# A change to a kernel

A Trainium2 kernel in Tile for eight cores. Each change is traced through the code before it is run; then its result is given, and at the end why.

## The inputs

From the reference program:

~~~python
D_MODEL = 1024
BATCH = 1
SEQ = 512
DEPTH = 2
D_MIX = D_MODEL
D_CONV = D_MIX // 2
CONV_WIDTH = 31
CONV_PAD = CONV_WIDTH // 2
HEAD_DIM = 64
N_Q_HEADS = (D_MIX - D_CONV) // HEAD_DIM
N_KV_HEADS = 2
GQA_GROUP = N_Q_HEADS // N_KV_HEADS
D_ATTN = N_Q_HEADS * HEAD_DIM
D_KV = N_KV_HEADS * HEAD_DIM
D_IN = 2 * D_CONV + D_ATTN + 2 * D_KV
WINDOW = 128
BLOCK = 128
D_FF = 2816
EPS = 1e-6
kernel_name = "hybrid_conformer_conv_swa_alibi_macaron"
_drawn_inputs = setup_float32
def setup_float32(seed: int = 0) -> dict:
    key = jax.random.key(0)
    ks = jax.random.split(key, 24)
    f32 = jnp.float32
    def nrm(k, shape, scale):
        return jax.random.normal(k, shape, f32) * scale
    def gain(k, shape):
        return 1.0 + 0.02 * jax.random.normal(k, shape, f32)
    return {
        "x": jax.random.normal(ks[0], (BATCH, SEQ, D_MODEL), f32),
        "ffn1_norm": gain(ks[1], (DEPTH, D_MODEL)),
        "ffn1_w_gate": nrm(ks[2], (DEPTH, D_MODEL, D_FF), D_MODEL ** -0.5),
        "ffn1_w_up": nrm(ks[3], (DEPTH, D_MODEL, D_FF), D_MODEL ** -0.5),
        "ffn1_w_down": nrm(ks[4], (DEPTH, D_FF, D_MODEL), D_FF ** -0.5),
        "mix_norm": gain(ks[5], (DEPTH, D_MODEL)),
        "w_in": nrm(ks[6], (DEPTH, D_MODEL, D_IN), D_MODEL ** -0.5),
        "conv_w": nrm(ks[7], (DEPTH, CONV_WIDTH, D_CONV), CONV_WIDTH ** -0.5),
        "conv_b": nrm(ks[8], (DEPTH, D_CONV), 0.01),
        "conv_ln_g": gain(ks[9], (DEPTH, D_CONV)),
        "conv_ln_b": nrm(ks[10], (DEPTH, D_CONV), 0.01),
        "attn_sink": nrm(ks[11], (DEPTH, N_Q_HEADS), 0.5),
        "out_norm_conv": gain(ks[12], (DEPTH, D_CONV)),
        "out_norm_attn": gain(ks[13], (DEPTH, D_ATTN)),
        "w_out": nrm(ks[14], (DEPTH, D_MIX, D_MODEL), D_MIX ** -0.5),
        "ffn2_norm": gain(ks[15], (DEPTH, D_MODEL)),
        "ffn2_w_gate": nrm(ks[16], (DEPTH, D_MODEL, D_FF), D_MODEL ** -0.5),
        "ffn2_w_up": nrm(ks[17], (DEPTH, D_MODEL, D_FF), D_MODEL ** -0.5),
        "ffn2_w_down": nrm(ks[18], (DEPTH, D_FF, D_MODEL), D_FF ** -0.5),
        "final_norm": gain(ks[19], (D_MODEL,)),
    }
def setup_float32(seed=0):
    import zlib
    import numpy as np
    out = dict(_drawn_inputs(seed))
    spreads = {}
    factors = {'ffn1_norm': 4.496,
     'conv_b': 3.895,
     'conv_ln_g': 12.707,
     'conv_ln_b': 27.69,
     'out_norm_conv': 18.704,
     'out_norm_attn': 16.702,
     'ffn2_norm': 7.03,
     'final_norm': 8.002}
    for name, (base, spread) in spreads.items():
        noise = np.random.default_rng([zlib.crc32(name.encode()), seed]).standard_normal(out[name].shape)
        drawn = base * np.exp(spread * noise) if base else spread * noise
        out[name] = __import__('jax').numpy.asarray(drawn.astype(out[name].dtype))
    for name, factor in factors.items():
        out[name] = (out[name] * factor).astype(out[name].dtype)
    return out
def setup_inputs():
    return {k: jnp.asarray(v).astype(jnp.bfloat16) for k, v in setup_float32(0).items()}
~~~

## The kernel

This version passes the check below. Parts that the changes do not touch are left out, as marked.

~~~python
import concourse.bass as bass
from concourse import mybir
BF = mybir.dt.bfloat16
F32 = mybir.dt.float32
I32 = mybir.dt.int32
ALU = mybir.AluOpType
ACTF = mybir.ActivationFunctionType
AX = mybir.AxisListType
D = 1024
SEQ = 512
NL = 2
C = 128
NC = 4
FF = 352
MT = [(0, 128), (128, 128), (256, 96)]
EPS = 1e-6
ALL = ("core_a", "core_b", "hbm")
def input_shard_spec():
    return {
        "ffn1_w_gate": (None, None, ALL),
        "ffn1_w_up": (None, None, ALL),
        "ffn1_w_down": (None, ALL, None),
# ... lines 23 to 37 left out
    def __init__(self):
        self.t = None
class Plan:
    def __init__(self):
        self.free = {}
        self.dma = 0.0
        self.recent = []
        self.begin = 1.6
        self.units = list(range(8))
        self.live = []
        self.now = 0.0
        self.seq = 0
    def find(self, k):
        return self.units[0] if self.units else None
    def grab(self, k):
        return self.units.pop(0)
    def give(self, key):
        self.units.append(key)
    def spawn(self, gen, prio, t=None):
        self.seq += 1
        item = [self.now if t is None else t, prio, self.seq, gen, None, None]
        self.live.append(item)
        self.step(item)
    def step(self, item, value=None):
        keep = self.now
        self.now = item[0]
        try:
            item[4] = item[3].send(value)
        except StopIteration:
            self.live.remove(item)
        self.now = keep
# ... lines 69 to 83 left out
    def keep_warm(self, t):
        f = self.free.get("PE", self.begin)
        n = int((t - f - 0.15) / FILL)
        if n <= 0 or not self.units:
            return
        for _ in range(n):
            self.filler(self.units[0])
        self.recent.append((f, f + n * FILL))
    def run(self):
        while self.live:
            best = None
            for item in self.live:
                t = self.start(item)
                if t is None:
                    continue
                key = (t if item[4][0] == "E" else t - 1e-3, item[1], item[2])
                if best is None or key < best[0]:
                    best = (key, item, t)
            assert best is not None, [i[4] for i in self.live]
            t0 = best[2]
            pick = best
            for item in self.live:
                t = self.start(item)
                if t is not None and item[4][0] == "E" and best[1][4][0] == "E" and item[4][1] == best[1][4][1] and t <= t0 + 0.1:
                    key = (item[1], t, item[2])
                    if key < (pick[1][1], pick[2], pick[1][2]):
                        pick = (None, item, t)
            item, t = pick[1], pick[2]
            value = None
            kind, a, b = item[4]
            if kind == "E" and a == "PE":
                self.keep_warm(t)
                busy = sum(min(y, t) - max(x, t - 3.4) for x, y in self.recent if y > t - 3.4)
                if busy < 1.25:
                    b = b * 1.55
                self.recent = [r for r in self.recent if r[1] > t - 3.4] + [(t, t + b)]
            if kind == "E":
                self.free[a] = t + b
                item[0] = t + b
                item[5] = a
            elif kind == "A":
                value = self.grab(a)
                item[0] = t
                item[5] = None
            else:
                item[0] = t
                if kind == "W":
                    item[5] = None
            self.step(item, value)
def PE(us):
    return ("E", "PE", us)
def DV(cols, k=0.00104):
    return ("E", "V", 0.065 + cols * k)
def AC(cols):
    return ("E", "A", 0.09 + cols * 0.00084)
def PL(cols):
    return ("E", "P", 0.36 + cols * 0.15)
def wait(ev):
    return ("W", ev, None)
def take(res):
    return ("A", res, None)
MM = 0.068
FILL = 0.22
PRIO = {k: 10 + i for i, k in enumerate(("1_0_01", "1_0_2", "1_0_3", "2_0_0", "2_0_1", "1_1_01", "2_0_23", "1_1_2", "1_1_3",
                                         "2_1_0", "2_1_1", "2_1_2", "2_1_3"))}
BUFS = {"hT": 3, "rb": 4, "gsc": 3, "fth": 3, "guq": 3, "cv": 3, "mx": 3, "pbx": 2}
ALIAS = {"srow": "row", "lnrow": "row", "ssr": "row", "sq0": "of", "junk": "of"}
SIZE = {"row": 2048, "of": 2048, "pbx": 4096, "hT": 1536, "gsc": 2048, "rr": 2048, "t1": 2048, "t2": 1024, "xsend": 512,
        "sq": 512, "xsf": 512}
class Kernel:
    def __init__(self, tc, ins, outs, pool, work, psum):
        self.tc, self.nc, self.ins, self.out = tc, tc.nc, ins, outs[0]
        self.pool, self.work, self.psum = pool, work, psum
        self.sem_i = 0
        self.loads = []
        self.held = []
        self.banks = [psum.tile([128, 512], F32, name=f"bank{i}", tag=f"bank{i}", bufs=1) for i in range(8)]
        self.plan = Plan()
        self.plan.filler = self.filler
    def rsq(self, t):
        self.nc.gpsimd.tensor_tensor(t, t, self.mhalf[:t.shape[0], :].to_broadcast(list(t.shape)), ALU.pow)
    def filler(self, key):
        self.nc.tensor.matmul(self.banks[key][:, 0:384], self.warm[:, 0:128], self.warm[:], start=True, stop=True)
    def P(self, shape, dt, name):
        return self.pool.tile(shape, dt, name=name)
    def W(self, shape, dt, tag, bufs=None):
# ... lines 170 to 177 left out
        t = self.work.tile([128, full // size], dt, name=name, tag=tag, bufs=bufs or BUFS.get(tag, 2))
# ... lines 179 to 183 left out
        return t
    def pget(self, shape, dt):
        n = 1
        for d in shape[1:]:
            n *= d
        size = n * (2 if dt == BF else 4)
        key = yield ("A", None, None)
        t = self.banks[key][:, 0:(size + 3) // 4]
        t = t[:shape[0]]
        if dt == BF:
            t = t.bitcast(BF)
        if len(shape) == 3:
            t = t.rearrange("p (a b) -> p a b", a=shape[1])
        self.held.append((t, key))
        return t
    def drop(self, t):
        for i, (o, key) in enumerate(self.held):
            if o is t:
                del self.held[i]
                self.plan.give(key)
                return
        raise KeyError
    def send(self, out_ap, in_ap, dur, ev=None, **kw):
        yield ("E", "P", 0.05)
        s = self.cc.sems[self.sem_i]
        self.sem_i += 1
        inc = self.cc.remote_dma_broadcast_einops(out_ap, in_ap, remote_sem=s, **kw)
        self.cc.wait_inc(s, inc, acquire=[out_ap])
        p = self.plan
        p.dma = max(p.dma, p.now + 0.5) + dur
        if ev is not None:
            ev.t = p.dma + 0.3
    def load(self, out, in_):
        i = self.nc.sync.dma_start(out=out, in_=in_)
        if len(self.loads) >= self.lag:
            self.tc.add_manual_dep(i.ins, self.loads[-self.lag].ins.name, mybir.DependencyInfo(mybir.DependencyClass.Sync, mybir.DependencyReason.DATA), reason="pace")
        self.loads.append(i)
    def load_ffn(self, l, n, first=False):
        nc, ins = self.nc, self.ins
# ... lines 223 to 247 left out
    def load_mix(self, l):
        nc, ins, pid = self.nc, self.ins, self.pid
        if l == 0:
            win = self.P([128, 8, 320], BF, f"win_{l}")
            wo = self.P([128, 8, 128], BF, f"wo_{l}")
        else:
            win, wo = self.wm[0]
        w = ins["w_in"][l].rearrange("(k p) c -> p k c", p=128)
        kv = self.kv
        offs = [pid * 64, pid * 64 + 512, pid * 64 + 1024, kv * 64 + 1536, kv * 64 + 1664]
        for i, o in enumerate(offs):
            self.load(win[:, :, i * 64:(i + 1) * 64], w[:, :, bass.ds(o, 64)])
        v = ins["w_out"][l].rearrange("(a r p) c -> a p r c", a=2, p=64)
        self.load(wo[0:64], v[0])
        self.load(wo[64:128], v[1])
        return win, wo
    def setup(self):
        nc, ins, pid = self.nc, self.ins, self.pid
        self.warm = self.P([128, 384], BF, "warm")
        nc.vector.memset(self.warm[:], 0.0)
        self.identf = self.P([128, 128], F32, "identf")
        di = self.P([128, 128], I32, "identi")
        nc.gpsimd.iota(di[:], pattern=[[-1, 128]], base=0, channel_multiplier=1)
        nc.vector.tensor_scalar(self.identf[:], di[:], 0, None, ALU.is_equal)
        self.ident = self.P([128, 128], BF, "ident")
        nc.vector.tensor_copy(self.ident[:], self.identf[:])
        self.ident4 = self.P([128, 128], BF, "ident4")
        nc.vector.tensor_scalar(self.ident4[:], self.identf[:], 4.0, None, ALU.mult)
        self.mhalf = self.P([128, 1], F32, "mhalf")
        nc.vector.memset(self.mhalf[:], -0.5)
# ... lines 278 to 283 left out
        self.onesh = self.P([9, 64], F32, "onesh")
        nc.vector.memset(self.onesh[:], 1.0 / 512)
        self.ysel = self.P([17, 2, 128], F32, "ysel")
        alt = self.W([17, 2], I32, "alt", 1)
        nc.gpsimd.iota(alt[:], pattern=[[1, 2]], base=0, channel_multiplier=1)
        row = self.W([17, 2], I32, "rowi", 1)
        nc.gpsimd.iota(row[:], pattern=[[0, 2]], base=0, channel_multiplier=1)
        alt2 = self.W([17, 2], I32, "alt2", 1)
        nc.vector.tensor_scalar(alt2[:], alt[:], 1, None, ALU.bitwise_and)
        alt3 = self.W([17, 2], F32, "alt3", 1)
        nc.vector.tensor_copy(alt3[:], alt2[:])
        low = self.W([17, 2], F32, "low", 1)
        nc.vector.tensor_scalar(low[:], row[:], 16, -1.0 / 512, ALU.is_lt, ALU.mult)
        nc.vector.tensor_mul(alt3[:], alt3[:], low[:])
        nc.vector.tensor_scalar(self.ysel[:], alt3[:].unsqueeze(2).to_broadcast([17, 2, 128]), 1.0 / 512, None, ALU.add)
        self.sel2b = self.P([128, 2], BF, "sel2b")
        nc.vector.memset(self.sel2b[:], 0.0)
        nc.vector.memset(self.sel2b[0:64, 0:1], 1.0)
        nc.vector.memset(self.sel2b[64:128, 1:2], 1.0)
        self.sel16 = self.P([128, 16], BF, "sel16")
        with nc.allow_low_precision("selector of ones and zeros"):
            nc.vector.tensor_reduce(self.sel16[:], self.identf[:].rearrange("q (r p) -> q p r", p=16), AX.X, ALU.add)
        self.stack = self.P([128, 64], F32, "stack")
        nc.vector.tensor_add(self.stack[:], self.identf[:, 0:64], self.identf[:, 64:128])
        self.h2 = self.P([128, 544], BF, "h2")
        nc.vector.memset(self.h2[:], 0.0)
        self.par = self.P([16, 128], BF, "par")
        nc.vector.memset(self.par[:], 0.0)
        self.cw = self.P([16, NL, 2, 64], BF, "cw")
        nc.vector.memset(self.cw[:], 0.0)
    def load_params(self):
        nc, ins, pid = self.nc, self.ins, self.pid
        par = self.par
        for i, (src, lo, n) in enumerate(((ins["mix_norm"], 0, 128), (ins["ffn2_norm"], 0, 128),
                                          (ins["ffn1_norm"][:, bass.ds(pid * 128, 128)], 0, 128), (ins["conv_b"], 0, 64),
                                          (ins["conv_ln_g"], 0, 64), (ins["conv_ln_b"], 0, 64),
                                          (ins["out_norm_conv"], 0, 64), (ins["out_norm_attn"], 64, 64))):
            nc.sync.dma_start(out=par[2 * i:2 * i + 2, lo:lo + n], in_=src[:, :])
        nc.sync.dma_start(out=self.cw[:, :, 0, :], in_=ins["conv_w"][:, 0:16].rearrange("l i c -> i l c"))
        nc.sync.dma_start(out=self.cw[0:15, :, 1, :], in_=ins["conv_w"][:, 16:31].rearrange("l i c -> i l c"))
        self.skb = self.P([128, 2], BF, "skb")
        nc.sync.dma_start(out=self.skb[:], in_=ins["attn_sink"].rearrange("l o -> (o l)").partition_broadcast(128))
        self.gfin = self.P([128, D], BF, "gfin")
    def setup2(self):
        nc, pid = self.nc, self.pid
        yield ("E", "P", 2.6)
        nc.gpsimd.memset(self.stA[:], D * EPS)
        nc.gpsimd.memset(self.stB[:], D * EPS)
        nc.gpsimd.memset(self.lnst[:, 0, :], 0.0)
        nc.gpsimd.memset(self.lnst[:, 1, :], 512 * EPS)
        nc.gpsimd.memset(self.yst[:], 512 * EPS)
        spare = self.spare
        di = spare[:, 0:768].bitcast(I32)
        yield ("E", "P", 0.5)
        nc.gpsimd.iota(di, pattern=[[-1, 384]], base=128, channel_multiplier=1)
        df = spare[:, 768:1536].bitcast(F32)
        yield DV(384)
        nc.vector.tensor_copy(df, di)
        ab = spare[:, 1536:2304].bitcast(F32)
        yield DV(384)
        nc.vector.scalar_tensor_tensor(ab, df, -1.0, df, ALU.mult, ALU.max)
        sl8 = self.P([128, 8], F32, "sl8")
        yield DV(64)
        for h in range(8):
            nc.vector.memset(sl8[:, h:h + 1], -(2.0 ** (-(h + 1))))
        slope = self.P([128, 1], F32, "slope")
        yield DV(384)
        nc.vector.tensor_copy(slope[:], sl8[:, bass.ds(pid, 1)])
        yield DV(384)
        nc.vector.tensor_scalar(df, ab, 128.5, -1e30, ALU.is_gt, ALU.mult)
        self.bias = self.P([128, 384], BF, "bias")
        yield DV(384)
        nc.vector.scalar_tensor_tensor(self.bias[:], ab, slope[:], df, ALU.mult, ALU.add)
        self.cd = []
        pars = self.P([128, 16], F32, "pars")
        p = (yield from self.pget([128, 16], BF))
        yield PE(0.1)
        nc.tensor.transpose(p, self.par[:], self.ident[0:16, 0:16])
        yield DV(16)
        nc.vector.tensor_copy(pars[:], p)
        yield DV(4)
        nc.vector.tensor_scalar(pars[:, 8:12], pars[:, 8:12], 0.5, None, ALU.mult)
        self.drop(p)
        self.g_mix, self.g_f2, self.g_f1, self.cb, self.lng, self.lnb, self.onc, self.ona = [pars[:, 2 * i:2 * i + 2] for i in range(8)]
        self.sink = self.P([128, 2], F32, "sink")
        yield DV(2)
        nc.vector.tensor_copy(self.sink[:], self.skb[:])
        for l in range(NL):
            pt = (yield from self.pget([128, 16], BF))
            yield PE(0.1)
            nc.tensor.transpose(pt, self.cw[:, l].rearrange("i a c -> i (a c)"), self.ident[0:16, 0:16])
            wt = self.P([128, 16], F32, f"cwt{l}")
            yield DV(16)
            nc.vector.tensor_scalar(wt[:], pt, 0.5, None, ALU.mult)
            self.drop(pt)
            cd = self.P([128, 16, 64], BF, f"cd{l}")
            yield ("E", "P", 1.9)
            nc.gpsimd.tensor_tensor(cd[:], self.stack[:].unsqueeze(1).to_broadcast([128, 16, 64]),
                                    wt[:].unsqueeze(2).to_broadcast([128, 16, 64]), ALU.mult)
            self.cd.append(cd)
    def rms_col(self, p, n, tag):
        v = self.W([128, n], F32, f"{tag}{n}", 4)
        yield DV(n)
        self.nc.vector.tensor_copy(v, p)
        self.drop(p)
        yield PL(n)
        self.rsq(v)
        return v
    def bcast(self, out, y, n=128):
        self.nc.tensor.matmul(out, y.to_broadcast([128, n]), self.identf[:], start=True, stop=True)
    def rms(self, st, g, ev, out, cols):
        nc = self.nc
        t0, n = g
        k = n // C
        yield wait(ev)
        out[3].t = self.plan.now
        p = (yield from self.pget([128, k], F32))
        yield PE(0.15 * k)
        for i in range(k):
            nc.tensor.matmul(p[:, i:i + 1], st[:, t0 + i * C:t0 + (i + 1) * C], self.onesd[:, 0:1], start=True, stop=True)
        y = (yield from self.rms_col(p, k, "rm"))
        out[1] = y
        out[4].t = self.plan.now
        b = (yield from self.pget([128, n], F32))
        yield PE(0.25 * k)
        for i in range(k):
            self.bcast(b[:, i * C:(i + 1) * C], y[:, i:i + 1])
        rb = self.W([128, n], F32, "rb")
        yield AC(n)
        nc.scalar.copy(rb, b)
        self.drop(b)
        out[0] = rb
        out[2].t = self.plan.now
    def rms_task(self, st, g, ev, prio, cols=False):
        out = [None, None, Event(), Event(), Event()]
        self.plan.spawn(self.rms(st, g, ev, out, cols), prio)
        return out
    def start_loads(self):
        nc, ins, pid = self.nc, self.ins, self.pid
        x = ins["x"][0]
        g8 = self.P([8, 128], BF, "g8")
# ... lines 425 to 427 left out
        xt = [wd[:, 0, :], wd[:, 1, :], wd[:, 2, :], wg[:].rearrange("p a b -> p (a b)")[:, 0:D]]
        def lx(t, eng):
            eng.dma_start(out=xt[t], in_=x[t * 128:(t + 1) * 128])
        def lp(i, eng):
            eng.dma_start(out=parts[i][0], in_=parts[i][1])
# ... lines 433 to 444 left out
        xo = self.spare[:, 2304:2816].rearrange("p (t f) -> p t f", t=NC)
        nc.sync.dma_start(out=xo, in_=x[:, bass.ds(pid * 128, 128)].rearrange("(t p) f -> p t f", p=128))
        return xt, g8, xo, w
    def start_x(self, t, xt, ev):
        nc = self.nc
        yield wait(ev)
        if t == 0:
            p = (yield from self.pget([128, 8], BF))
            yield PE(0.1)
            nc.tensor.transpose(p, self.g8[:], self.ident[0:8, 0:8])
            self.g8c = self.P([128, 8], F32, "g8c")
            yield DV(8)
            nc.vector.tensor_copy(self.g8c[:], p)
            self.drop(p)
            self.ss = self.P([128, NC], F32, "ss")
        sq = self.W([128, D], BF, "sq0", 2)
        yield AC(1024)
        nc.scalar.activation(sq, xt[t], ACTF.Square, scale=1.0 / 32, accum_out=self.ss[:, t:t + 1])
        p = (yield from self.pget([128, 8, 128], BF))
        yield PE(0.8)
        for k in range(8):
            nc.tensor.transpose(p[:, k, :], xt[t][:, k * 128:(k + 1) * 128], self.ident[:])
        yield DV(1024)
        nc.vector.tensor_tensor(self.xgS[t // 2][:, :, (t % 2) * C:(t % 2) * C + C], p[:],
                                self.g8c[:].unsqueeze(2).to_broadcast([128, 8, 128]), ALU.mult)
        self.drop(p)
    def start_r(self, t0, k, out):
        nc = self.nc
        v = self.W([128, k], F32, f"ss1{k}", 2)
        yield DV(k)
        nc.vector.tensor_scalar(v, self.ss[:, t0:t0 + k], EPS, None, ALU.add)
        yield PL(k)
        self.rsq(v)
        b = (yield from self.pget([128, k * C], F32))
        yield PE(0.25 * k)
        for i in range(k):
            nc.tensor.matmul(b[:, i * C:(i + 1) * C], v[:, i:i + 1].to_broadcast([128, 128]), self.identf[:], start=True, stop=True)
        rb = self.W([128, k * C], F32, "rb")
        yield AC(k * C)
        nc.scalar.copy(rb, b)
        self.drop(b)
        out[0] = rb
    def pr(self, bufs, g):
        t0, n = g
        return bufs[t0 // 256][:, :, t0 % 256:t0 % 256 + n]
    def evict(self, p, hT, m, M, n, rb, ev, left, done):
        nc = self.nc
        yield wait(ev)
        gs = self.W([128, 2, n], F32, "gsc")
        yield DV(2 * n)
        rb = rb[0]
        nc.vector.tensor_tensor(gs[:M], p[:M], rb[:M].unsqueeze(1).to_broadcast([M, 2, n]), ALU.mult)
        self.drop(p)
        th = self.W([128, n], F32, "fth")
        yield AC(n)
# ... lines 500 to 503 left out
        yield DV(n)
        nc.vector.scalar_tensor_tensor(hT[:M, m, :], th[:M], 1.0, q[:M], ALU.add, ALU.mult)
        left.append(m)
        if len(left) == 3:
            done.t = self.plan.now
    def ffn(self, w, xgs, g, ready, rout, pe, k_outer, prio, arrive, last):
        nc = self.nc
        wg, wu, wd = w
        n = g[1]
        yield wait(ready)
        yield wait(pe)
        xg = self.pr(xgs, g)
        hT = self.W([128, 3, n], BF, "hT")
        left, done = [], Event()
        if k_outer:
            ps = []
            for _ in MT:
                ps.append((yield from self.pget([128, 2, n], F32)))
            for k in range(8):
                yield PE(6 * MM * n / 128)
                for m, (o, M) in enumerate(MT):
                    for j, ww in enumerate((wg, wu)):
                        nc.tensor.matmul(ps[m][:M, j, :], ww[:, k, o:o + M], xg[:, k, :], start=k == 0 and j == 0, stop=k == 7,
                                         skip_group_check=True)
            for m, (o, M) in enumerate(MT):
                self.plan.spawn(self.evict(ps[m], hT, m, M, n, rout, rout[2], left, done), prio)
        else:
            for m, (o, M) in enumerate(MT):
                p = (yield from self.pget([128, 2, n], F32))
                for j, ww in enumerate((wg, wu)):
                    yield PE(8 * MM * n / 128)
                    for k in range(8):
                        nc.tensor.matmul(p[:M, j, :], ww[:, k, o:o + M], xg[:, k, :], start=k == 0, stop=k == 7)
                self.plan.spawn(self.evict(p, hT, m, M, n, rout, rout[2], left, done), prio)
        if xgs is self.xgS and g[0] == 3 * C:
            self.w2[0] = self.load_ffn(0, 2)
        self.pe_turn()
        yield wait(done)
        if last:
            yield from self.last_down(wd, hT, g, arrive)
# ... lines 544 to 546 left out
        state = []
        out = Event()
        def ev(oo, p):
            if oo % 2 == 0 or n == 256:
                yield AC(512)
                nc.scalar.copy(pb[:, per * oo:per * oo + per, :], p[:])
            else:
                yield DV(256)
                nc.vector.tensor_copy(pb[:, 4:6, :], p[:, 0:2])
                yield AC(256)
                nc.scalar.copy(pb[:, 6:8, :], p[:, 2:4])
            self.drop(p)
            state.append(oo)
            if len(state) == 8 // per:
                out.t = self.plan.now
        for oo in range(8 // per):
            p = (yield from self.pget([128, per, n], F32))
            for i in range(per):
                o = per * oo + i
                yield PE(3 * MM * n / 128)
                for m, (_, M) in enumerate(MT):
                    nc.tensor.matmul(p[:, i, :], wd[:M, m, o * 128:(o + 1) * 128], hT[:M, m, :], start=m == 0, stop=m == 2)
            self.plan.spawn(ev(oo, p), prio)
        yield wait(out)
        yield from self.send(self.pr(self.R, g), pb, 0.73 * n / 128, arrive, rearrange="R p S f -> S p R f")
    def pe_turn(self):
        self.turn.t = self.plan.now
    def reduce(self, g, ev):
        nc = self.nc
        t0, n = g
        yield wait(ev)
        R, x = self.pr(self.R, g), self.x[:, t0:t0 + n]
        t1 = self.W([128, 4, n], BF, "t1")
# ... lines 580 to 587 left out
        yield DV(n)
        nc.vector.scalar_tensor_tensor(x, t3, 0.25, x, ALU.mult, ALU.add)
    def gather(self, g, gain, l, xgs, st, ev, evs, prio):
        nc = self.nc
# ... lines 592 to 595 left out
        def stat():
            yield AC(n)
            nc.scalar.activation(sq, x, ACTF.Square)
            p = (yield from self.pget([1, n], F32))
            yield PE(MM * n / 128 + 0.05)
            nc.tensor.matmul(p, self.ones[:], sq, start=True, stop=True)
            sr = self.W([1, n], F32, "srow")
            yield AC(n)
            nc.scalar.copy(sr, p)
            self.drop(p)
            yield from self.send(st[0:8, t0:t0 + n], sr, 0.03, evs, repeat="R p f -> S (R p) f")
        yield AC(n)
        nc.scalar.activation(xs, x, ACTF.Copy, scale=gain[:, l:l + 1])
        self.plan.spawn(stat(), prio)
        yield from self.send(self.pr(xgs, g), xs, 0.73 * n / 128, ev, repeat="R p f -> S p R f")
    def win(self, l, g, ev, rout, done, prio):
        nc = self.nc
        t0, n = g
        k2 = n // C
        yield wait(ev)
        yield wait(rout[3])
        win, xg = self.wm[l][0], self.pr(self.xgA, g)
        sl = slice(t0, t0 + n)
# ... lines 619 to 625 left out
        for i in range(k2):
            for k in range(8):
                nc.tensor.matmul(v[:, i, :], xg[:, k, i * C:(i + 1) * C], win[:, k, 256:320], start=k == 0, stop=k == 7)
        yield wait(rout[2])
        rb = rout[0]
        gt = self.W([64, n], F32, "gt")
# ... lines 632 to 642 left out
        self.drop(p)
        yield wait(rout[4])
        y = rout[1]
        for i in range(k2):
# ... lines 647 to 650 left out
    def win_gate(self, l, g, gt, ar, done, prio):
        nc = self.nc
        t0, n = g
        yield AC(n)
        nc.scalar.activation(gt, gt, ACTF.Tanh, scale=0.5)
        z = 1 if t0 == 0 else 0
        yield ("E", "V", 0.02)
        yield DV(n)
        nc.vector.scalar_tensor_tensor(self.h2[0:64, 15 + t0:15 + t0 + n], gt, 1.0, ar, ALU.add, ALU.mult)
        yield DV(n)
        nc.vector.scalar_tensor_tensor(self.h2[64:128, t0 - 1 + z:t0 - 1 + n], gt[:, z:], 1.0, ar[:, z:], ALU.add, ALU.mult)
        done[0].t = self.plan.now
    def conv(self, l, g, ev, arrive):
        nc = self.nc
        t0, n = g
        yield wait(ev)
        p = (yield from self.pget([64, n], F32))
        cd = self.cd[l]
# ... lines 669 to 689 left out
    def attn(self, l, b, yt, ysq, off, ev, done):
# ... lines 691 to 693 left out
        bo = (lo - (b - 1)) * C
        yield wait(ev)
        s = (yield from self.pget([128, 384], F32))
        yield PE(2 * MM * n / 128)
# ... lines 698 to 735 left out
        yield AC(C)
        nc.scalar.activation(yt[64:128, off:off + C], po[64:128], ACTF.Copy, scale=self.ona[64:128, l:l + 1])
        yield AC(C)
        nc.scalar.activation(ysq[64:128, off:off + C], po[64:128], ACTF.Square)
        self.drop(po)
        done.t = self.plan.now
    def conv2(self, l, g, yt, ysq, ev, attn_done, arrY, arrS, prio):
        nc = self.nc
        t0, n = g
        k = n // C
        st = self.lnst
        yield wait(ev)
        q = (yield from self.pget([128, 2, k], F32))
        yield PE(0.3 * k)
        for a in range(2):
            for i in range(k):
                nc.tensor.matmul(q[:, a, i:i + 1], st[:, a, t0 + i * C:t0 + (i + 1) * C], self.onesh[:, 0:1], start=True, stop=True)
        m = self.W([128, 2, k], F32, f"lnm{k}")
        yield DV(2)
        nc.vector.tensor_copy(m, q)
        self.drop(q)
        m2 = self.W([128, k], F32, f"lnm2{k}")
        yield DV(2)
# ... lines 759 to 762 left out
        yield DV(1)
        nc.vector.tensor_scalar(ve, ve, EPS, None, ALU.max)
        yield PL(k)
        self.rsq(ve)
        pm = (yield from self.pget([64, n], F32))
        yield PE(0.25 * k)
        for i in range(k):
# ... lines 770 to 772 left out
        nc.vector.tensor_sub(z1, self.cv[t0], pm)
        self.drop(pm)
        pr = (yield from self.pget([64, n], F32))
        yield PE(0.25 * k)
        for i in range(k):
            self.bcast(pr[:, i * C:(i + 1) * C], ve[:, i:i + 1], 64)
        yield DV(n)
        nc.vector.tensor_mul(z1, z1, pr)
        self.drop(pr)
        th = self.W([64, n], F32, "lth")
        yield AC(n)
        nc.scalar.activation(th, z1, ACTF.Tanh, scale=self.lng[0:64, l:l + 1], bias=self.lnb[0:64, l:l + 1])
        zz = self.W([64, n], F32, "zz")
        yield DV(n)
        nc.vector.tensor_scalar(zz, z1, self.lng[0:64, l:l + 1], self.lnb[0:64, l:l + 1], ALU.mult, ALU.add)
        yield DV(n)
        nc.vector.scalar_tensor_tensor(th, th, 1.0, zz, ALU.add, ALU.mult)
        for a in attn_done:
            yield wait(a)
        def stat():
            yield AC(n)
            nc.scalar.activation(ysq[0:64, :], th, ACTF.Square)
            s = (yield from self.pget([2, n], F32))
            yield PE(MM * n / 128 + 0.05)
            nc.tensor.matmul(s, self.sel2b[:], ysq, start=True, stop=True)
            sr = self.W([2, n], F32, "ssr")
            yield AC(n)
            nc.scalar.copy(sr, s)
            self.drop(s)
            yield from self.send(self.yst[0:16, t0:t0 + n], sr, 0.03, arrS, repeat="R p f -> S (R p) f")
        self.plan.spawn(stat(), prio)
        yield DV(n)
        nc.vector.tensor_scalar(yt[0:64, :], th, self.onc[0:64, l:l + 1], None, ALU.mult)
        yield from self.send(self.pr(self.Y, g), yt, 0.73 * n / 128, arrY, repeat="R p f -> S p R f")
    def wout(self, l, g, arrY, arrS, ev, evs, prio, last):
        nc = self.nc
        t0, n = g
        k = n // C
        wo, Y, st = self.wm[l][1], self.pr(self.Y, g), self.yst
        rr = self.W([128, 2, n], F32, "rr")
        rdone, rnear = Event(), Event()
        def scales():
            yield wait(arrS)
            p = (yield from self.pget([128, 2, k], F32))
            yield PE(0.15 * k)
            for i in range(k):
                nc.tensor.matmul(p[:, :, i], st[:, t0 + i * C:t0 + (i + 1) * C], self.ysel[:, :, 0], start=True, stop=True)
            rnear.t = self.plan.now
            y = self.W([128, 2, k], F32, f"ry{k}")
            yield DV(2)
            nc.vector.tensor_copy(y, p)
            self.drop(p)
            yield PL(2 * k)
            self.rsq(y.rearrange("p a k -> p (a k)"))
            b = (yield from self.pget([128, 2, n], F32))
            yield PE(0.5 * k)
            for a in range(2):
# ... lines 830 to 832 left out
            nc.scalar.copy(rr, b)
            self.drop(b)
            rdone.t = self.plan.now
        self.plan.spawn(scales(), prio)
        yield wait(arrY)
        yield wait(rnear)
        pw = (yield from self.pget([128, 2, 256], F32))
        pv = (yield from self.pget([128, 2, 256], F32))
        po, pa = pw[:, 0, :n], pv[:, 0, :n]
        yield PE(12 * MM * n / 128)
        for r in range(8):
            nc.tensor.matmul(po, wo[0:64, r, :], Y[0:64, r, :], start=r == 0, stop=r == 7, skip_group_check=True)
            nc.tensor.matmul(pa, wo[64:128, r, :], Y[64:128, r, :], start=r == 0, stop=r == 7, skip_group_check=True)
        yield wait(rdone)
        t = self.W([128, n], F32, "wo1")
        yield DV(n)
        nc.vector.tensor_mul(t, po, rr[:, 0, :])
        self.drop(pw)
        t2 = self.W([128, n], F32, "wo2")
        yield DV(n)
        nc.vector.tensor_mul(t2, pa, rr[:, 1, :])
        self.drop(pv)
        x = self.x[:, t0:t0 + n]
        yield DV(n)
# ... lines 857 to 859 left out
        if last:
            self.plan.spawn(self.last_x(g), prio + 5)
        yield from self.gather(g, self.g_f2, l, self.xgB, self.stB, ev, evs, prio)
    def last_down(self, wd, hT, g, arrive):
        nc = self.nc
# ... lines 865 to 867 left out
        for f in range(2):
            p = (yield from self.pget([128, 512], F32))
            yield PE(12 * MM)
            for m, (_, M) in enumerate(MT):
                nc.tensor.matmul(p[:], hT[:M, m, :], wd[:M, m, f * 512:(f + 1) * 512], start=m == 0, stop=m == 2)
            parts.append(p)
        yield AC(512)
        nc.scalar.copy(pb[:, 0:512], parts[0][:])
        self.drop(parts[0])
        yield DV(256)
        nc.vector.tensor_copy(pb[:, 512:768], parts[1][:, 0:256])
        yield AC(256)
        nc.scalar.copy(pb[:, 768:1024], parts[1][:, 256:512])
        self.drop(parts[1])
        yield from self.send(self.Rf[c], pb, 0.73, arrive, rearrange="R (S p) f -> S (R p) f")
    def last_x(self, g):
        t0, n = g
        k = n // C
        xs = self.W([128, 8, k, 16], BF, "xsf")
        yield AC(n)
        self.nc.scalar.copy(xs, self.x[:, t0:t0 + n].rearrange("p (k s q) -> p s k q", k=k, s=8))
        yield from self.send(self.Xr[:, :, t0 // C:t0 // C + k, :], xs, 0.1 * k, None, rearrange="R p S k q -> S p R k q")
    def finish(self, c, ev):
        nc = self.nc
        yield wait(ev)
        pf = []
        for f in range(2):
            pf.append((yield from self.pget([16, 512], F32)))
        ss = self.W([16, 2], F32, "ssf")
        junk = self.W([16, 512], BF, "junk")
        for f in range(2):
            yield PE(8 * MM)
            for r in range(4):
                nc.tensor.matmul(pf[f][:, r * 128:(r + 1) * 128], self.Xr[:, 4 * f + r, c, :], self.ident4[:],
                                 start=r == 0, stop=False, skip_group_check=True)
            nc.tensor.matmul(pf[f][:], self.sel16[:], self.Rf[c][:, f * 512:(f + 1) * 512], start=False, stop=True,
                             skip_group_check=True)
            yield AC(512)
            nc.scalar.activation(junk, pf[f][:], ACTF.Square, scale=0.25, accum_out=ss[:, f:f + 1])
        s1 = self.W([128, 1], F32, "s1f")
        yield DV(60)
        nc.vector.tensor_scalar(s1[0:16], ss[:, 0:1], ss[:, 1:2], 1.0 / D, ALU.add, ALU.mult)
        y = self.W([16, 1], F32, "s2f")
        yield DV(1)
        nc.vector.tensor_scalar(y, s1[0:16], EPS, None, ALU.add)
        yield PL(1)
        self.rsq(y)
        of = self.W([16, D], BF, "of")
        for f in range(2):
            fs = slice(f * 512, (f + 1) * 512)
            yield DV(512)
            nc.vector.scalar_tensor_tensor(of[:, fs], pf[f][:], y, self.gfin[0:16, fs], ALU.mult, ALU.mult)
            self.drop(pf[f])
        yield from self.send(self.O[c], of, 0.73, None, repeat="R p f -> S (R p) f")
        nc.sync.dma_start(out=self.out[0, c * C:(c + 1) * C, :], in_=self.O[c])
    def run(self):
        nc, tc = self.nc, self.tc
        self.pid = nc.partition_id()
        self.kv = self.pid // 4
        self.lag = 2
        two = range(2)
        self.xgA = [self.P([128, 8, 256], BF, f"xgA{c}") for c in two]
        self.xgB = [self.P([128, 8, 256], BF, f"xgB{c}") for c in two]
        self.xgC = [self.P([128, 8, 256], BF, f"xgC{c}") for c in two]
        self.R = [self.P([128, 8, 256], BF, f"R{c}") for c in two]
        self.Y = [self.P([128, 8, 256], BF, f"Y{c}") for c in two]
        self.yst = self.P([17, SEQ], F32, "yst")
        self.lnst = self.P([9, 2, SEQ], F32, "lnst")
        self.stA = self.P([9, SEQ], F32, "stA")
        self.stB = self.P([9, SEQ], F32, "stB")
        self.Xr = self.P([128, 8, NC, 16], BF, "Xr")
        self.Rf = [self.R[c // 2][:, (c % 2) * 4:(c % 2) * 4 + 4, :].rearrange("p a b -> p (a b)") for c in range(NC)]
        self.O = [self.xgC[c // 2][:, (c % 2) * 4:(c % 2) * 4 + 4, :].rearrange("p a b -> p (a b)") for c in range(NC)]
        self.qT = self.P([64, SEQ], BF, "qT")
        self.kT = self.P([64, SEQ], BF, "kT")
        self.v = self.P([128, NC, 64], BF, "v")
        self.cv = {}
        self.turn = Event()
        self.w21 = (self.P([128, 8, FF], BF, "wg2_1"), self.P([128, 8, FF], BF, "wu2_1"), self.P([128, 3, D], BF, "wd2_1"))
        self.w20 = (self.P([128, 8, FF], BF, "wg2_0"), self.P([128, 8, FF], BF, "wu2_0"), self.P([128, 3, D], BF, "wd2_0"))
        self.xgS = [w[:].rearrange("p a b -> p (a b)")[:, 0:2048].rearrange("p (k f) -> p k f", k=8) for w in self.w20[:2]]
        xt, self.g8, xo, w10 = self.start_loads()
        self.setup()
        self.load_params()
        shared = [t[:] for t in (*self.xgA, *self.xgB, *self.xgC, *self.R, *self.Y, self.yst, self.lnst, self.stA, self.stB,
                                 self.Xr)]
        with tc.collective(replica_groups=[list(range(8))], shared_outs=shared, sems=90) as cc:
            self.cc = cc
            self.w10 = w10
            self.wm = [None, None]
            w1, w2 = [w10, None], [None, None]
            ET = mybir.EngineType
            with tc.manual_schedule(engines={ET.PE, ET.Activation, ET.DVE, ET.Pool}):
                self.flow(xt, xo, w1, w2)
    def flow(self, xt, xo, w1, w2):
        plan = self.plan
        self.w2 = w2
        G = {"01": (0, 256), "0": (0, 128), "1": (128, 128), "2": (256, 128), "3": (384, 128), "23": (256, 256)}
        E = {}
        def ev(name):
            return E.setdefault(name, Event())
        def startup():
            for t in range(NC):
                e = Event()
                e.t = (3.6, 4.4, 9.2, 12.2)[t]
                yield from self.start_x(t, xt, e)
                if t == 1:
                    out = [None, None, ev("r1_0_01")]
                    E["rout1_0_01"] = out
                    plan.spawn(chain(self.start_r(0, 2, out), out), 1)
                    ev("x1_0_01").t = max(plan.now, 7.5)
                if t > 1:
                    out = [None, None, ev(f"r1_0_{t}")]
                    E[f"rout1_0_{t}"] = out
                    plan.spawn(chain(self.start_r(t, 1, out), out), 1)
                    ev(f"x1_0_{t}").t = plan.now
            self.wm[0] = self.load_mix(0)
            plan.spawn(later(), 8)
        def later():
            e = Event()
            e.t = 12.0
            yield wait(e)
            yield from self.setup2()
            p = (yield from self.pget([128, NC, 128], BF))
            yield PE(0.3)
            for t in range(NC):
                self.nc.tensor.transpose(p[:, t, :], xo[:, t, :], self.ident[:])
            self.x = self.P([128, SEQ], F32, "xres")
            yield DV(512)
            self.nc.vector.tensor_copy(self.x[:], p.rearrange("p a b -> p (a b)"))
            self.drop(p)
            ev("setup").t = plan.now
        def chain(gen, out):
            yield from gen
            out[2].t = plan.now
        def ffn_seq(l, n, groups):
            for i, s in enumerate(groups):
                g = G[s]
                key = f"{n}_{l}_{s}"
                last = n == 2 and l == NL - 1
                first = n == 1 and l == 0
                if not first:
                    E["rout" + key] = self.rms_task(self.stA if n == 1 else self.stB, g, ev("st" + key), 2)
                w = (w1 if n == 1 else w2)[l]
                pe = Event()
                pe.t = 0.0
                prio = 10 + i + (100 if n == 2 else 0) + l * 1000
                prio = PRIO[key]
                yield from wrapped_ffn(w, n, l, s, key, g, last, False, prio)
        def wrapped_ffn(w, n, l, s, key, g, last, ko, prio):
            ready = ev("x" + key)
            yield wait(ready)
            z = Event()
            z.t = 0.0
            nxt = Event()
            self.turn = nxt
            def body():
                yield from self.ffn(w, (self.xgC if l else self.xgS) if n == 1 else self.xgB, g, ready, E["rout" + key], z, ko, prio, ev("A" + key), last)
                if n == 1 and s == "3" and l == 0:
                    w1[1] = self.load_ffn(1, 1)
                ev("F" + key).t = plan.now
            plan.spawn(body(), prio)
            yield wait(nxt)
        def rg(l, n, s):
            g = G[s]
            key = f"{n}_{l}_{s}"
            yield wait(ev("setup"))
            yield from self.reduce(g, ev("A" + key))
            if n == 1:
                yield from self.gather(g, self.g_mix, l, self.xgA, self.stA, ev(f"xm_{l}_{s}"), ev(f"stm_{l}_{s}"), 3)
            else:
                nk = {"0": "0", "1": "1", "23": "23"}[s]
                yield from self.gather(g, self.g_f1, 1, self.xgC, self.stA, ev(f"x1h_{nk}"), ev(f"st1h_{nk}"), 3)
        def both(a, b, c):
            yield wait(a)
            yield wait(b)
            c.t = plan.now
        def mix(l):
            last = l == NL - 1
            yt = {s: self.W([128, G[s][1]], BF, "yt" + s, 1) for s in ("0", "1", "23")}
            ysq = {s: self.W([128, G[s][1]], BF, "ysq" + s, 1) for s in ("0", "1", "23")}
            for s, p in (("01", 3), ("2", 4), ("3", 5)):
                plan.spawn(rg(l, 1, s), p)
                r = self.rms_task(self.stA, G[s], ev(f"stm_{l}_{s}"), p, True)
                plan.spawn(self.win(l, G[s], ev(f"xm_{l}_{s}"), r, (ev(f"h_{l}_{s}"), ev(f"q_{l}_{s}")), p), p)
            for s, src, p in (("0", "01", 3), ("1", "2", 4), ("23", "3", 5)):
                bl = [(int(c), i) for i, c in enumerate(s)]
                plan.spawn(self.conv(l, G[s], ev(f"h_{l}_{src}"), ev(f"ln_{l}_{s}")), p)
                done = []
                for b, i in bl:
                    d = Event()
                    done.append(d)
                    plan.spawn(self.attn(l, b, yt[s], ysq[s], i * C, ev(f"q_{l}_{src}"), d), p)
                plan.spawn(self.conv2(l, G[s], yt[s], ysq[s], ev(f"ln_{l}_{s}"), done, ev(f"Y_{l}_{s}"), ev(f"ys_{l}_{s}"), p), p)
                plan.spawn(self.wout(l, G[s], ev(f"Y_{l}_{s}"), ev(f"ys_{l}_{s}"), ev(f"xw_{l}_{s}"), ev(f"stw_{l}_{s}"), p, last), p)
        def main():
            for l in range(NL):
                last = l == NL - 1
                if l == 1:
                    E["x1_1_01"] = Event()
                    plan.spawn(both(ev("x1h_0"), ev("x1h_1"), E["x1_1_01"]), 1)
                    E["st1_1_01"] = Event()
                    plan.spawn(both(ev("st1h_0"), ev("st1h_1"), E["st1_1_01"]), 1)
                    for s in ("2", "3"):
                        E[f"x1_1_{s}"] = ev("x1h_23")
                        E[f"st1_1_{s}"] = ev("st1h_23")
                groups = ("01", "2", "3")
                seq = ffn_seq(l, 1, groups)
                started = mix_later(l)
                plan.spawn(started, 1)
                yield from seq
                g2 = ("0", "1", "2", "3") if last else ("0", "1", "23")
                for s in g2:
                    src = "23" if s in "23" else s
                    E[f"x2_{l}_{s}"] = ev(f"xw_{l}_{src}")
                    E[f"st2_{l}_{s}"] = ev(f"stw_{l}_{src}")
                    if last:
                        plan.spawn(self.finish(int(s), ev(f"A2_{l}_{s}")), 2)
                    else:
                        plan.spawn(rg(l, 2, s), 4)
                yield from ffn_seq(l, 2, g2)
                if not last:
                    self.wm[1] = self.load_mix(1)
                    w2[1] = self.load_ffn(1, 2)
                    self.load(self.gfin[:], self.ins["final_norm"][:].partition_broadcast(128))
                    plan.spawn(scale_gain(), 50)
        def scale_gain():
            e = Event()
            e.t = plan.now + 20.0
            yield wait(e)
            yield DV(512)
            self.nc.vector.tensor_scalar(self.gfin[:], self.gfin[:], 0.25, None, ALU.mult)
        def mix_later(l):
            yield wait(ev(f"A1_{l}_01"))
            mix(l)
        plan.spawn(startup(), 1, 0.0)
        plan.spawn(main(), 1, 0.0)
        plan.run()
def kernel(tc, ins, outs):
    with (
        tc.sbuf_pool(name="keep", bufs=1) as pool,
        tc.sbuf_pool(name="work", bufs=2) as work,
        tc.psum_pool(name="psum", bufs=2) as psum,
    ):
        Kernel(tc, ins, outs, pool, work, psum).run()
~~~

## The check

Each version is built for the chip and then run in the instruction-level simulator with its race detector on. The run must end, and the outputs must be finite and agree with the reference within bounds. A version can fail by a data race, a semaphore race, a deadlock, NaN or inf, wrong values, a read of memory that it has not written, or a refusal by the build. The simulator fills memory that was never written with NaN and refuses most reads of bytes that still belong to an earlier tile. Tile gives a tile its slot at its first write; tiles of one tag take their slots in the order in which the code first writes them, while other ready work may be reordered; a deadlock over slots is found when the kernel is built.

## Change 1, to the kernel above

~~~diff
--- before.py
+++ after.py
@@ -326,6 +326,22 @@
         self.gfin = self.P([128, D], BF, "gfin")
     def setup2(self):
         nc, pid = self.nc, self.pid
+        self.cd = []
+        pars = self.P([128, 16], F32, "pars")
+        p = (yield from self.pget([128, 16], BF))
+        yield PE(0.1)
+        nc.tensor.transpose(p, self.par[:], self.ident[0:16, 0:16])
+        yield DV(16)
+        nc.vector.tensor_copy(pars[:], p)
+        yield DV(4)
+        nc.vector.tensor_scalar(pars[:, 8:12], pars[:, 8:12], 0.5, None, ALU.mult)
+        self.drop(p)
+        self.g_mix, self.g_f2, self.g_f1, self.cb, self.lng, self.lnb, self.onc, self.ona = [pars[:, 2 * i:2 * i + 2] for i in range(8)]
+        self.sink = self.P([128, 2], F32, "sink")
+        yield DV(2)
+        nc.vector.tensor_copy(self.sink[:], self.skb[:])
+    def setup3(self):
+        nc, pid = self.nc, self.pid
         yield ("E", "P", 2.6)
         nc.gpsimd.memset(self.stA[:], D * EPS)
         nc.gpsimd.memset(self.stB[:], D * EPS)
@@ -354,20 +370,6 @@
         self.bias = self.P([128, 384], BF, "bias")
         yield DV(384)
         nc.vector.scalar_tensor_tensor(self.bias[:], ab, slope[:], df, ALU.mult, ALU.add)
-        self.cd = []
-        pars = self.P([128, 16], F32, "pars")
-        p = (yield from self.pget([128, 16], BF))
-        yield PE(0.1)
-        nc.tensor.transpose(p, self.par[:], self.ident[0:16, 0:16])
-        yield DV(16)
-        nc.vector.tensor_copy(pars[:], p)
-        yield DV(4)
-        nc.vector.tensor_scalar(pars[:, 8:12], pars[:, 8:12], 0.5, None, ALU.mult)
-        self.drop(p)
-        self.g_mix, self.g_f2, self.g_f1, self.cb, self.lng, self.lnb, self.onc, self.ona = [pars[:, 2 * i:2 * i + 2] for i in range(8)]
-        self.sink = self.P([128, 2], F32, "sink")
-        yield DV(2)
-        nc.vector.tensor_copy(self.sink[:], self.skb[:])
         for l in range(NL):
             pt = (yield from self.pget([128, 16], BF))
             yield PE(0.1)
@@ -997,6 +999,7 @@
             self.nc.vector.tensor_copy(self.x[:], p.rearrange("p a b -> p (a b)"))
             self.drop(p)
             ev("setup").t = plan.now
+            yield from self.setup3()
         def chain(gen, out):
             yield from gen
             out[2].t = plan.now
~~~

### Trace

1. Hunks in order.
 - `setup2` now begins with the parameter block: `self.cd = []`, `pars`, one PSUM bank by `pget`, the eight gain views and `self.sink`.
 - A new `setup3` takes the Pool memsets of `stA`, `stB`, `lnst`, `yst`, then `di/df/ab` in `spare`, `slope`, `self.bias`.
 - The parameter block disappears between `bias` and the `cd` loop.
 - `later` calls `setup3` after `ev("setup").t = plan.now`. No shape, tag or size changes.

2. Names and operands of the moved parameter block. `self.par` is zeroed in `setup` and filled in `load_params`, both before `flow`; `self.skb` is loaded there too. The transpose takes `[16,128]` to PSUM `[128,16]` with `ident[0:16, 0:16]`, as before. Its readers are still emitted after the DMAs that fill `par`, so Tile makes them wait. `self.cd = []` precedes both appends. This closes.

3. The `spare` columns. `di` is 0:768, `df` 768:1536, `ab` 1536:2304, `xo` 2304:2816. Reading `xo` before writing the others loses nothing, since 2304 is where `xo` begins. What `spare` aliases is left out, so a later weight load could reuse it. Old last use: the `xo` transposes, after memsets 2.6, iota 0.5, five DVE steps of 0.46 and one of 0.13, the parameters and two `cd` steps of 1.9, roughly 11 us after `later` starts. New last use: the `bias` step, at about 3 to 4 us for parameters and `xo`, then 2.6 + 0.5 + 2.45, roughly 9 us. It is not clearly later than before, so the printed lines give no new clobber.

4. What did `ev("setup")` guard? `rg` does `yield wait(ev("setup"))`, then reduces into `self.x` and gathers with `self.g_mix`. Both are still written before the event: `tensor_copy(self.x[:], ...)` immediately precedes it. What has lost the guard: the memsets, `self.bias`, `self.cd`.

5. Can a remote write reach `stA` before its memset? The planner emits in order of start time. `startup` is sequential: token tile 0 starts at 3.6 and ends near 6.5, tile 1 near 9.4, tile 2 near 12.6, tile 3 near 16. So `later` runs from about 16. Its PE steps have priority 8 against 10 for the FFN, but wait for a running chunk of about 1.1 us; the memsets start near 19 to 20.

6. The first FFN send. Group "01" starts near 9.4: six PE chunks of 16 * 0.068 = 1.09 us, plus tiles 2 and 3 transposing, ends near 17.6. Eviction completes `hT` near 19.5. Down is eight steps of 0.41, then an ACT copy: the send is near 23. The memsets are planned about 3 us before it.

7. Is that order enough across cores? `stat` on core A follows `reduce`, which follows A's wait for R data from every core, B included. B's contribution is issued by `send` on B's Pool queue after B's memsets there. The Trainium skill calls that queue strict FIFO; it also warns that the eight Q7 cores are not held together by successive Pool instructions. Completion before issue of the DMA is therefore the thin part. The memset-to-send relation is of the same kind as before the change, but with less work between. `lnst` and `yst` are written remotely only after a further exchange, `xgA`, whose sends come later on Pool.

8. Does `conv` find `self.cd[0]`, and `attn` find `self.bias`? `setup3` starts near 20; `bias` is made near 26, `cd[0]` near 28, `cd[1]` near 30. The "01" data arrives near 25; then come reduce, gather, a transfer of about 0.5 + 1.46 + 0.3, and `win`: over 6 us, so `h` and `q` come after 31. `cd[1]` is used only in layer 1. The body of `attn` is partly left out; it waits on `ev` first. Later Pool work may delay `cd`, but its priority 8 competes with gather priority 3 only for short 0.05 steps and `PL`.

9. Banks. `later` still holds one bank at a time and drops it: `self.drop(p)` precedes each next `pget`. No cycle appears. DMA waits do not change, since `xo`, `par` and `skb` loads were all issued beforehand.

10. No certain fault is found. The riskiest access is the memset of `stA` against remote statistics; it closes on Pool emission before the first `send` and on `yield wait(ev)` in `reduce`. Were the estimate off by 3 us, a data race would be first. The forecast is a pass.

Verdict before the run: it passes the check (chance of passing: 70 in 100).

### Result

The version failed with a data race.

~~~text
concourse.bass_interp.WorkerRaceCondition: Worker process crashed during simulation: 1 (exit code 1), 2 (exit code 1), 3 (exit code 1), 4 (exit code 1), 5 (exit code 1), 6 (exit code 1), 7 (exit code 1), 8 (exit code 1)
Worker 1 raised bass_rust.RaceCondition: Multi-core race on stA_130: prior op issued by core 0, current op issued by core 2 (detected on core 0)
WRITE(stA_130) without proper synchronization with prior op WRITE(stA_130) which is core 0 Pool instruction #12, but this WRITE is only synchronized with core 0 Pool instructions through #11.
Prior Instruction I-402 :  PL Memset wait:S[DMAHOSTGEN0_88]>=16 out=[dt.float32@stA_130_set:[[512, 9], [1, 512]]] mode=Const constant=981874621  layer=timed_kernel
Current Instruction I-672 :  PL RemoteDMABroadcastHostgenTriggerAnt wait:S[Activation_88]>=24 out=[dt.float32@stA_130_set:[[512, 8], [1, 256]]] in=[dt.float32@srow_664_set:[[512, 1], [1, 256]]] contiguous_bytes=1024 remote_sem=104 remote_sem_name=collective_3_88 local_sem_update=SyncUpdate(sync_type='semaphore', id=191, ant_name='DMAHOSTGEN0_88', update_mode='sem-add-imm', update_value=16, update_reg=None) src_stride_d=0 src_stride_i=0 src_stride_j=0 dst_stride_s=262144 dst_stride_i=0 dst_stride_j=0 dim_i=1 dim_j=1 dst_shared=False cce=0 cce_dtype=0 replica_group_size=8 port_peer_only=False  l [cut]
Prior Instruction Traceback:
File "kernel.py", line 1115, in kernel
Kernel(tc, ins, outs, pool, work, psum).run()
File "kernel.py", line 963, in run
self.flow(xt, xo, w1, w2)
File "kernel.py", line 1108, in flow
plan.run()
File "kernel.py", line 132, in run
self.step(item, value)
File "kernel.py", line 65, in step
item[4] = item[3].send(value)
File "kernel.py", line 1002, in later
yield from self.setup3()
~~~

## Trying a fix

Core 2's `srow` push into core 0's `stA` (I-672) is ordered behind core 0's Pool instructions only through #11; the `stA` memset, I-402, is #12. Core 2 sends statistics after `reduce`, hence after core 0's R data, so that knowledge is only as new as core 0's first R send. I-402 waits for `DMAHOSTGEN0_88>=16`. The memsets moved behind the parameter block, the `xo` transposes and the `self.x` copy. Step 7 named the pair but dismissed it. The block must be ordered, and not only emitted, before the first send. `lnst`, `yst` and `stB` are remote destinations too, so all five memsets return to the head of `setup2`; `bias` and `cd` stay deferred.

~~~diff
--- before.py
+++ after.py
@@ -327,4 +327,10 @@
     def setup2(self):
         nc, pid = self.nc, self.pid
+        yield ("E", "P", 2.6)
+        nc.gpsimd.memset(self.stA[:], D * EPS)
+        nc.gpsimd.memset(self.stB[:], D * EPS)
+        nc.gpsimd.memset(self.lnst[:, 0, :], 0.0)
+        nc.gpsimd.memset(self.lnst[:, 1, :], 512 * EPS)
+        nc.gpsimd.memset(self.yst[:], 512 * EPS)
         self.cd = []
         pars = self.P([128, 16], F32, "pars")
@@ -343,10 +349,4 @@
     def setup3(self):
         nc, pid = self.nc, self.pid
-        yield ("E", "P", 2.6)
-        nc.gpsimd.memset(self.stA[:], D * EPS)
-        nc.gpsimd.memset(self.stB[:], D * EPS)
-        nc.gpsimd.memset(self.lnst[:, 0, :], 0.0)
-        nc.gpsimd.memset(self.lnst[:, 1, :], 512 * EPS)
-        nc.gpsimd.memset(self.yst[:], 512 * EPS)
         spare = self.spare
         di = spare[:, 0:768].bitcast(I32)
~~~

The first step of `setup2` is again the same Pool step as in the passing kernel, so the planner places the five memsets where it did there, ahead of the first R send. No tile, bank or semaphore is added. The remaining risk is what the race may have hidden: `bias` and the `cd` tiles come later than in the passing kernel, and a weight load may reuse `spare`. The failing version already built with them deferred, so a pass is likely. Chance of passing: 84 in 100.

The patched version passed the check.

The run confirms that, with the five memsets back at the head of `setup2`, the detector finds no race; nothing was run on a chip. The patch cures the fault by where the planner places the memsets on Pool, not by an added event. It gives up deferring the memsets past `ev("setup")`, and keeps `bias` and `cd` deferred. That `lnst` is written by peers rests on left-out `conv` lines. No hunk was tested alone, and no event ties the block to the first `send`.

## Why change 1 failed

A peer's write is ordered only behind what this core's work had ordered before the signals that the write follows. The message shows one case: core 2's write is ordered behind core 0's Pool instructions through #11, and the memset is #12. The declared count on R holds the peer's own later accesses to R, and nothing of `stA` on this core.

In the passing kernel the memsets opened `setup2`, ahead of the first send (likely; its queue is not printed). `ev("setup")` delays only local `rg` and protects no peer.

On a chip only the checker objects: no harm is shown, since core 2's write also needs a reduce and a gather after that same send.

The trace in hindsight. Step 6 is not enough: "The memsets are planned about 3 us before it". Two estimated chains were subtracted and the result taken as an order. Contention in the longer chain was not replayed: `pick` uses priority only among starts within 0.1, so priority 8 does not reserve an engine for `later`. The change puts further PE and DVE steps, and two `pget` calls, in front of the memsets. Step 5's start "near 19 to 20" and step 8's "`setup3` starts near 20" are estimates of the same chain and are no better supported. The printed text showed that no event ties the memsets to the first `send`; the patched version relies on the planner's order as well, but with the block back at the first step of `setup2`.

Step 4 noticed that the memsets had "lost the guard" but did not ask whether that guard had ever bound a peer. Step 7 put the thin part in completion before the send, and the message turns on that. Its statement that B's `send` is issued "after B's memsets there" does not show them complete at that send, and its claim that the relation was "of the same kind as before" fell with the result.

Step 9's "DMA waits do not change" was argued from the loads alone. Step 10 named the right pair, but its "closes on Pool emission before the first `send`" does not hold: emission ahead of that send does not show the memset complete there.

To carry over. When initialisation of a buffer that peers write is moved later, check that it is ordered before a send from this core that every peer's first write to that buffer follows. A few microseconds of margin in a planner's estimates do not establish that order.
